# A change to a kernel

A Trainium2 kernel in raw Bass. Each change is traced through the code before it is run; then its result is given, and at the end why.

## The inputs

From the reference program:

~~~python
D_MODEL = 1024
BATCH = 1
SEQ = 256
DEPTH = 2
MEM_LEN = 256
HEAD_DIM = 64
N_SELF_HEADS = 12
N_KV_HEADS_SWA = 3
N_CROSS_HEADS = 4
SWA_WINDOW = 128
BLOCK = 128
ROPE_THETA = 10000.0
D_FF = 3584
N_EXPERTS = 8
TOP_K = 2
RMS_EPS = 1e-6
N_MIXERS = 2
MAX_START = 4096
SELF_W = N_SELF_HEADS * HEAD_DIM
KV_W_SWA = N_KV_HEADS_SWA * HEAD_DIM
CROSS_W = N_CROSS_HEADS * HEAD_DIM
IN_W_SWA = SELF_W + 2 * KV_W_SWA + CROSS_W
IN_W_SB = 3 * SELF_W + CROSS_W
MIX_W = SELF_W + CROSS_W
kernel_name = "hybrid_swa_stickbreak_memx_moe"
_drawn_inputs = setup_inputs
def setup_inputs(seed: int = 0) -> dict:
    key = jax.random.key(seed)
    ks = jax.random.split(key, 32)
    f32 = jnp.float32
    def nrm(k, shape, fan_in):
        return jax.random.normal(k, shape, f32) * (fan_in ** -0.5)
    def gain(k):
        return 1.0 + 0.05 * jax.random.normal(k, (D_MODEL,), f32)
    x = jax.random.normal(ks[0], (BATCH, SEQ, D_MODEL), f32)
    mem = jax.random.normal(ks[1], (BATCH, MEM_LEN, D_MODEL), f32)
    start = jax.random.randint(ks[2], (BATCH, 1), 0, MAX_START, dtype=jnp.int32)
    positions = start + jnp.arange(SEQ, dtype=jnp.int32)[None, :]
    return {
        "x": x,
        "mem": mem,
        "positions": positions,
        "l0_attn_pre_g": gain(ks[3]),
        "l0_mem_g": gain(ks[4]),
        "l0_w_in": nrm(ks[5], (D_MODEL, IN_W_SWA), D_MODEL),
        "l0_w_mem_kv": nrm(ks[6], (D_MODEL, 2 * CROSS_W), D_MODEL),
        "l0_sinks": 0.5 * jax.random.normal(ks[7], (N_SELF_HEADS,), f32),
        "l0_w_out": nrm(ks[8], (MIX_W, D_MODEL), MIX_W),
        "l0_attn_post_g": gain(ks[9]),
        "l0_ffn_pre_g": gain(ks[10]),
        "l0_w_gate": nrm(ks[11], (D_MODEL, D_FF), D_MODEL),
        "l0_w_up": nrm(ks[12], (D_MODEL, D_FF), D_MODEL),
        "l0_w_down": nrm(ks[13], (D_FF, D_MODEL), D_FF),
        "l0_ffn_post_g": gain(ks[14]),
        "l1_attn_pre_g": gain(ks[15]),
        "l1_mem_g": gain(ks[16]),
        "l1_w_in": nrm(ks[17], (D_MODEL, IN_W_SB), D_MODEL),
        "l1_w_mem_kv": nrm(ks[18], (D_MODEL, 2 * CROSS_W), D_MODEL),
        "l1_w_out": nrm(ks[19], (MIX_W, D_MODEL), MIX_W),
        "l1_attn_post_g": gain(ks[20]),
        "l1_ffn_pre_g": gain(ks[21]),
        "l1_w_router": nrm(ks[22], (D_MODEL, N_EXPERTS), D_MODEL),
        "l1_w_gate": nrm(ks[23], (N_EXPERTS, D_MODEL, D_FF), D_MODEL),
        "l1_w_up": nrm(ks[24], (N_EXPERTS, D_MODEL, D_FF), D_MODEL),
        "l1_w_down": nrm(ks[25], (N_EXPERTS, D_FF, D_MODEL), D_FF),
        "l1_ffn_post_g": gain(ks[26]),
    }
def setup_inputs(seed=0):
    import zlib
    import numpy as np
    out = dict(_drawn_inputs(seed))
    spreads = {}
    factors = {'l1_mem_g': 8.0}
    for name, (base, spread) in spreads.items():
        noise = np.random.default_rng([zlib.crc32(name.encode()), seed]).standard_normal(out[name].shape)
        drawn = base * np.exp(spread * noise) if base else spread * noise
        out[name] = __import__('jax').numpy.asarray(drawn.astype(out[name].dtype))
    for name, factor in factors.items():
        out[name] = (out[name] * factor).astype(out[name].dtype)
    return out
~~~

## The kernel

This version passes the check below. Parts that the changes do not touch are left out, as marked.

~~~python
from contextlib import ExitStack
import concourse.bass as bass
from concourse import mybir
P = 128
D = 1024
KD = D // P
S = 256
NT = S // P
HD = 64
NH = 12
NKV = 3
NC = 4
# ... lines 13 to 18 left out
NE = 8
CAP = 96
# ... lines 21 to 53 left out
U32 = mybir.dt.uint32
NORMS = ["l0_mem_g", "l0_attn_pre_g", "l0_attn_post_g", "l0_ffn_pre_g", "l1_mem_g", "l0_ffn_post_g",
         "l1_attn_pre_g", "l1_attn_post_g", "l1_ffn_pre_g", "l1_ffn_post_g"]
# ... lines 57 to 64 stand in the diff
PAIR_BEFORE = {p: PAIRS[n - 2] for n, p in enumerate(PAIRS) if n >= 2}
MIX1 = (6, 4)
STORES = (((0, D),), ((0, D // 2), (D // 2, D)))
G = 32
NGRP = CAP // G
# ... lines 70 to 73 left out
class Banks:
# ... lines 75 to 77 left out
        self.at = {}
# ... lines 79 to 81 left out
        self.at[label] = (bank, n + 1)
        return self.drained[bank], n
    def full(self, label):
        bank, n = self.at[label]
        return self.filled[bank], n
    def empty(self, label):
        bank, n = self.at[label]
        return self.drained[bank], n
    def full_sem(self, label):
        return self.filled[self.at[label][0]]
    def empty_sem(self, label):
        return self.drained[self.at[label][0]]
def trunk(nc, t):
    with ExitStack() as ctx:
        def sb(name, shape, dt=F32):
            return ctx.enter_context(nc.sbuf_tensor(name, shape, dt))
        def sem(name):
            return ctx.enter_context(nc.semaphore(name))
# ... lines 100 to 108 left out
        hres = sb("hres", [P, NT, D])
# ... lines 110 to 112 left out
        xn = sb("xn", [P, NT, D])
        reg_a = sb("reg_a", [P, 2 * D])
        reg_b = sb("reg_b", [P, 2 * D])
        with ExitStack() as low:
            mixT = low.enter_context(nc.sbuf_tensor("mixT", [P, KD, S], F32))
        mixT_r = sb("mixT_r", [P, KD, S], F32R)
        gains = sb("gains", [P, NG, D])
        with ExitStack() as low:
            work = low.enter_context(nc.sbuf_tensor("work", [P, 5632], F32))
        sb("work_below", [P, 5632])
        ident = sb("ident", [P, P])
# ... lines 124 to 127 left out
        iota_s = sb("iota_s", [P, P])
        iota_i = work[:, 0:P].bitcast(I32)
        before = work[:, P:2 * P]
# ... lines 131 to 138 left out
        sinks = sb("sinks", [P, NH])
        nsinks = sb("nsinks", [P, NH])
        mhalf = sb("mhalf", [P, 1])
# ... lines 142 to 154 stand in the diff
        mask2 = sb("mask2", [P, NT, 2, NE])
        chosen = sb("chosen", [P, NT, NE])
# ... lines 157 to 159 left out
        rank = sb("rank", [P, NT, NE])
# ... lines 161 to 181 left out
        psum = ctx.enter_context(nc.psum_tensor("psum", [P, 8, 512], F32))
        memT = reg_a[:, :].rearrange("p (k s) -> p k s", k=KD)
        xT = reg_b[:, :].rearrange("p (k s) -> p k s", k=KD)
# ... lines 185 to 209 left out
        picked = picked_flat.rearrange("p (g k s) -> p g k s", g=NGRP, k=KD)
# ... lines 211 to 214 left out
        pick = work[:, 2560:2816].rearrange("p (t s) -> p t s", t=NT)
# ... lines 216 to 220 left out
        pickT = mixT_r[:, 0:3, :].rearrange("p n (t s) -> p n t s", t=NT)
        LAST_SLOTS = ((0, 0, CAP, 0), (0, CAP, P, 0), (1, 0, 2 * G, G), (1, 2 * G, P, G))
# ... lines 223 to 229 stand in the diff
        ys = nc.dram_tensor("ys", (SLOTS + P, D), F32, kind="Internal").ap()
        table = nc.dram_tensor("table", (NJ * P, 4), I32, kind="Internal").ap()
# ... lines 232 to 239 left out
        def bank(b, lo=0, hi=512):
            return psum[:, b, lo:hi]
# ... lines 242 to 249 left out
        small_in = sem("small_in")
        gain_row_in, ones_ok = [sem(f"gain_row{i}_in") for i in range(2)], sem("ones_ok")
        row_hi, row_lo = sem("row_hi"), sem("row_lo")
        gain_in = [sem(f"gain{i}_in") for i in range(NG)]
        consts, ident_ok = sem("consts"), sem("ident_ok")
        summed, rstd_ok, scaled, added = sem("summed"), sem("rstd_ok"), sem("scaled"), sem("added")
        act_chain, dve_chain, pool_chain = sem("act_chain"), sem("dve_chain"), sem("pool_chain")
        angles, sines = sem("angles"), sem("sines")
        roped = sem("roped")
        max_ok, norm_ok = sem("max_ok"), sem("norm_ok")
# ... lines 260 to 273 stand in the diff
        zeros_ok, cleared, pick_last_ok = sem("zeros_ok"), sem("cleared"), sem("pick_last_ok")
        parts_in = [sem(f"parts{tt}_in") for tt in range(NT)]
        whole_in = [sem(f"whole{tt}_in") for tt in range(NT)]
        end_squared, end_gained = sem("end_squared"), sem("end_gained")
# ... lines 278 to 283 left out
        bk = Banks(filled, drained)
# ... lines 285 to 306 left out
        for kind, b, half in pieces:
# ... lines 308 to 353 left out
        cut1_free = {}
# ... lines 355 to 381 left out
        def _(pe):
# ... lines 383 to 396 left out
            def begin(label, b):
                s, n = bk.fill(label, b)
                if n > 0:
                    pe.wait_ge(s, n)
            def end(ins, label):
# ... lines 402 to 408 stand in the diff
                        for c in range(4):
                            k = 4 * hf + c
                            ins = pe.transpose(bank(banks[2 * tt + hf], c * P, (c + 1) * P),
                                               src[:, tt, k * P:(k + 1) * P], ident[:, :])
                        end(ins, label)
            def turned(tag, tt=None):
                for u in range(NT):
                    if tt in (None, u):
                        for hf in range(2):
                            pe.wait_ge(*bk.empty((tag, u, hf)))
            def memory_kv(layer, srcT, banks):
# ... lines 420 to 422 left out
                for half in range(2):
                    w.landed(half)
                    for tt in range(NT):
                        pe.wait_ge(*bk.empty(("mem0T", tt, half)))
# ... lines 427 to 496 left out
            def scores(u, layer, i, tt, q, k, keys):
                lo, hi = keys
                masked = layer == 0 and i < NKV
                K = hi - lo
# ... lines 501 to 802 left out
            def drained_all(*labels):
                for label in labels:
                    pe.wait_ge(*bk.empty(label))
# ... lines 806 to 809 left out
            drained_all(("qcT", 1), ("kmT", 1), ("vm", 1))
# ... lines 811 to 816 left out
            drained_all(("q", 2), ("k", 2))
# ... lines 818 to 827 left out
            drained_all(("v1b", 0), ("v1b", 1))
            stick_weigh(4, 4)
            stick_weigh(5, 5)
            drained_all(("q", 0), ("k", 0))
# ... lines 832 to 836 left out
            drained_all(("v1a", 0), ("v1a", 1))
            stick_weigh(0, 4)
            stick_weigh(1, 5)
            drained_all(("q", 1), ("k", 1))
            stick_scores(2)
            stick_scores(3)
            def mix_part1(tt, hf, ks):
                label = ("mix", 1, tt, hf)
                if tt == 0 and ks[0] == 0:
                    begin(label, MIX1[tt] + hf)
                for k in ks:
                    if k < 6 or hf == 0:
                        i, c = 10 + 2 * (k // 4) + hf, k % 4
                    else:
                        i, c = CUT1 - 1, k % 2
                    wait_cut1(i)
                    w = cut1_at(i, 2 if i >= CUT1 - 2 else 4)
                    ins = thrice(bank(MIX1[tt] + hf), mix1(k, slice(tt * P, (tt + 1) * P)),
                                 [y[:, c, :] for y in w], k == (0, 4)[tt], k == 3)
# ... lines 856 to 868 stand in the diff
            mix_part1(0, 0, (4, 5, 6, 7))
            ins = mix_part1(1, 0, (4, 5, 6, 7))
            ins.then_inc(used, 1)
            n_used[0] += 1
            cut1_free[12] = (used, n_used[0])
# ... lines 874 to 885 left out
            for hf in range(2):
                mix_part1(1, hf, (0, 1))
            mix_late(1)
            def keep_running(n):
                pe.wait_ge(drained[1], bk.count[1])
# ... lines 891 to 925 stand in the diff
            pe.matmul(bank(5, 0, NE), before_b[:, :], chosen_b[:, 0, :], start=True, stop=True)
            pe.matmul(bank(5, NE, 2 * NE), ones_b[:, :], chosen_b[:, 0, :], start=True, stop=False)
            pe.matmul(bank(5, NE, 2 * NE), before_b[:, :], chosen_b[:, 1, :], start=False, stop=True)
            pe.matmul(bank(5, 2 * NE, 3 * NE), ones_b[:, :], chosen_b[:, 0, :], start=True, stop=False)
            ins = pe.matmul(bank(5, 2 * NE, 3 * NE), ones_b[:, :], chosen_b[:, 1, :], start=False, stop=True)
            end(ins, ("rank",))
# ... lines 932 to 943 stand in the diff
                pe.wait_ge(drained[b], bk.count[b])
            def expert_job(j, last, second_half=None):
# ... lines 946 to 1030 left out
        def _(act):
# ... lines 1032 to 1036 left out
            def copy(label, out, src, scale=None):
                act.wait_ge(*bk.full(label))
                act.activation(out, src, ACT.Copy, scale=1.0 if scale is None else scale)\
                    .then_inc(bk.empty_sem(label), 1)
            def square_sum(norm, tt, out, src):
                act.activation(out, src, ACT.Square, accum_out=ssq[:, norm, tt:tt + 1]).then_inc(summed, 1)
# ... lines 1043 to 1047 left out
            def exps(u, i, layer, nk):
                K = nk * P
# ... lines 1050 to 1055 left out
                for b in range(2):
                    for s2 in range(2):
                        h = 2 * s2 + b
                        ins = act.activation(probs[:, u % 2, b, s2, 0:K], bank(2 * (u % 2) + b, s2 * K, (s2 + 1) * K),
                                             ACT.Exp, scale=SCALE, bias=nmax[:, u, h:h + 1],
                                             accum_out=psum_e[:, u, h:h + 1])
# ... lines 1062 to 1157 left out
            def pre_norm(norm, tt, n_added):
                act.wait_ge(added, n_added + tt + 1)
                square_sum(norm, tt, (spare if norm == FPRE1 else xn)[:, tt, :], hres[:, tt, :])
# ... lines 1161 to 1217 left out
            def soft_high_in(p):
                for b in range(2):
                    act.wait_ge(*bk.empty(("z", p, b)))
                    act.activation(soft_hi[:, p % 2, b], soft[:, p % 2, b], ACT.Copy).then_inc(soft_high, 1)
            def stick_exp(p):
                for b in range(2):
                    act.wait_ge(*bk.full(("zc", p, b)))
                if p in PAIR_BEFORE:
                    act.wait_ge(*bk.full(("os", PAIR_BEFORE[p])))
                for b in range(2):
                    ins = act.activation(stick[:, p % 2, b, :], bank(2 * (p % 2) + b, 0, 384), ACT.Exp)
                    ins.then_inc(bk.empty_sem(("zc", p, b)), 1)
# ... lines 1230 to 1274 left out
            cut_high1st(14)
            stick_exp(2)
# ... lines 1277 to 1314 stand in the diff
                def gate(blk):
                    w = FB_E[blk] // QUAD
# ... lines 1317 to 1319 left out
                    act.activation(act_e[:, 0:NGRP * w].rearrange("p (g c) -> p g c", g=NGRP),
                                   psum[:, 0:NGRP, 0:w], ACT.Silu).then_inc(gate_out, 1)
                gate(0)
                gate(1)
                if last:
# ... lines 1325 to 1333 left out
                    for tt in range(NT):
                        act.wait_ge(whole_in[tt], 16)
                        act.activation(psum[:, 2 + 2 * tt:4 + 2 * tt, :].rearrange("p a b -> p (a b)"), part0[:, tt, :],
                                       ACT.Copy).then_inc(below_ok, 1)
# ... lines 1338 to 1348 left out
                act.activation(y_sb[0:G, 512:1024], psum[3 * G:4 * G, 6, :], ACT.Copy).then_inc(y_low_ok, 1)
                act.activation(y_sb[0:CAP, 0:512], psum[0:CAP, 6, :], ACT.Copy,
                               scale=gate_of[0:CAP, bass.ds(j, 1)]).then_inc(y_out, 1)
# ... lines 1352 to 1358 left out
            for tt in range(NT):
                act.wait_ge(back_full, tt + 1)
                for hf in range(2):
                    if hf == 1:
                        act.wait_ge(end_gained, 2 * tt + 1)
                    act.activation(spare[:, tt, hf * 512:(hf + 1) * 512], bank(2 + 2 * tt + hf), ACT.Square,
                                   scale=D ** -0.5, accum_out=ssq2[:, tt, hf:hf + 1]).then_inc(end_squared, 1)
        @block.vector
        def _(dve):
# ... lines 1368 to 1372 left out
            def copy(label, out, src, scale=None):
                dve.wait_ge(*bk.full(label))
                ins = dve.tensor_copy(out, src) if scale is None else \
                    dve.tensor_scalar(out, src, scale, None, ALU.mult)
                ins.then_inc(bk.empty_sem(label), 1)
            def inverse_rms(norm, tt):
                dve.wait_ge(rstd_ok, NORM_COUNT[norm, tt])
            def gain_here(norm, tt):
                if tt == 0:
                    dve.wait_ge(gain_in[norm % NG], 16 * (norm // NG))
            def scale_rows(norm, tt, out, src):
                gain_here(norm, tt)
                inverse_rms(norm, tt)
# ... lines 1386 to 1392 stand in the diff
                    copy(label, dst[:, 4:8, tt * P:(tt + 1) * P],
# ... lines 1394 to 1400 stand in the diff
            def post_norm(norm, tt, labels, out):
                at = bk.at[labels + (tt, 0)][0]
                gain_here(norm, tt)
                dve.wait_ge(summed, NORM_COUNT[norm, tt])
                add_normed(norm, tt, out, psum[:, at:at + 2, :].rearrange("p a b -> p (a b)"))
                for hf in range(2):
                    dve.sem_inc(bk.empty_sem(labels + (tt, hf)), 1)
            def pre_norm(norm, tt, src):
                scale_rows(norm, tt, xn[:, tt, :], src[:, tt, :])
            def row_max(u, layer, i, tt, nk):
                K = nk * P
                for b in range(2):
                    dve.wait_ge(*bk.full(("s", u, b)))
                src = psum[:, 2 * (u % 2):2 * (u % 2) + 2, 0:2 * K].rearrange("p b (h k) -> p b h k", h=2)
# ... lines 1415 to 1420 left out
                else:
                    dve.tensor_scalar(nmax[:, u, :], nmax[:, u, :], -SCALE, None, ALU.mult).then_inc(max_ok, 1)
            def normalise(u, layer, i, nk):
                for b in range(2):
                    dve.wait_ge(*bk.empty(("s", u, b)))
# ... lines 1426 to 1450 left out
            def lower_part(label, out, src, high):
                n_part[0] += 1
                dve.wait_ge(part_hi, n_part[0])
                dve.tensor_tensor(out, src, high.bitcast(F32), ALU.subtract).then_inc(bk.empty_sem(label), 1)
            def cut_rest(m, n, count):
                dve.wait_ge(hi_ok, count)
                dve.tensor_tensor(w_lo[:, m % CUT, :], raw[:, n % RAW, :],
                                  w_hi[:, m % CUT, :].bitcast(F32), ALU.subtract).then_inc(lo_ok, 1)
# ... lines 1459 to 1464 left out
            def cut_rest_in(i):
                dve.wait_ge(hi_ok, i + 1)
                hi, lo = cut0_parts(i)
                dve.tensor_tensor(lo, cut0_raw(i), hi.bitcast(F32), ALU.subtract).then_inc(lo_ok, 1)
            def scale_first(norm, src):
                b = bk.at["gain", norm, 0][0]
                for hf in range(2):
                    dve.wait_ge(*bk.full(("gain", norm, hf)))
                for tt in range(NT):
                    inverse_rms(norm, tt)
# ... lines 1475 to 1481 stand in the diff
            dve.tensor_tensor(row_parts[1], gains[0:1, PRE0, :], row_parts[0].bitcast(F32), ALU.subtract)\
                .then_inc(row_lo, 1)
            scale_first(MEM0, memb)
            drain_turned("mem0T", memT)
            scale_first(PRE0, hres)
# ... lines 1487 to 1490 left out
            cut_rest_in(2)
            dve.wait_ge(small_in, 16 * 3)
# ... lines 1493 to 1498 stand in the diff
            a, n = rope_s[:, 0, :, :], rope_s[:, 1, :, :]
            link(dve.tensor_scalar(n, a, 1.0 / TWO_PI, ROUND, ALU.mult, ALU.add))
            link(dve.tensor_scalar(n, n, -ROUND, None, ALU.add))
            for part in (TP1, TP2, TP3):
                link(dve.scalar_tensor_tensor(out=a, in0=n, scalar=-part, in1=a, op0=ALU.mult, op1=ALU.add))
# ... lines 1504 to 1513 left out
            for n, (tag, tt) in enumerate(ROPE):
# ... lines 1515 to 1520 left out
                dve.wait_ge(*bk.full(label))
# ... lines 1522 to 1528 left out
                ins.then_inc(bk.empty_sem(label), 1)
                dve.wait_ge(*bk.empty(label))
                if tag == "b":
                    dve.wait_ge(*bk.full(("qT", "a", tt)))
# ... lines 1533 to 1593 left out
            def softplus(p):
                x = soft[:, p % 2, :, :]
                dve.wait_ge(soft_a, PAIR_COUNT[p])
                for b in range(2):
                    dve.scalar_tensor_tensor(out=x[:, b, :], in0=bank(2 * (p % 2) + b, 0, 384), scalar=0.0,
                                             in1=x[:, b, :], op0=ALU.max, op1=ALU.add)\
                        .then_inc(bk.empty_sem(("z", p, b)), 1)
# ... lines 1601 to 1649 left out
            soft_low_in(2)
            soft_low_in(3)
            cut_rest1st(13)
# ... lines 1653 to 1685 stand in the diff
                link(dve.max(top_v[:, tt, :], logits))
                dve.max_index(top_i[:, tt, :], top_v[:, tt, :], logits).then_inc(bk.empty_sem(("logits", tt)), 1)
            dve.wait_ge(*bk.empty(("logits", 0)))
            dve.wait_ge(*bk.empty(("logits", 1)))
# ... lines 1690 to 1695 left out
            dve.wait_ge(*bk.full(("rank",)))
            dve.scalar_tensor_tensor(out=rank[:, :, :], in0=bank(5, 0, NT * NE).rearrange("p (t e) -> p t e", t=NT),
                                     scalar=1.0, in1=chosen[:, :, :], op0=ALU.add, op1=ALU.mult)\
# ... lines 1699 to 1710 stand in the diff
            dve.wait_ge(*bk.empty(("rank",)))
            link(dve.tensor_scalar(slot_of[:, :, :], rank[:, :, :], -1.0, None, ALU.add))
            link(dve.tensor_scalar(over[:, 1, :], over[:, 0, :], float(CAP), None, ALU.is_gt))
            link(dve.scalar_tensor_tensor(out=over[:, 3, :], in0=over[:, 0, :], scalar=float(2 * CAP),
                                          in1=over[:, 1, :], op0=ALU.is_gt, op1=ALU.add))
            link(dve.tensor_tensor_scan(over[:, 2, :], ones[:, 0:NE], over[:, 3, :], 0.0, ALU.mult, ALU.add))
            for c in range(2):
                dve.tensor_scalar(job_f[:, MAX_OVER + c:MAX_OVER + c + 1], over[:, 2, NE - 1:NE], float(NE - c), None,
                                  ALU.add)
            link(dve.tensor_tensor(over_sel[:, :, :], over[:, 2, :].unsqueeze(1).to_broadcast((P, MAX_OVER, NE)),
# ... lines 1721 to 1728 stand in the diff
            link(dve.reciprocal(gate2[:, :, 2:3], gate2[:, :, 2:3]))
            link(dve.tensor_tensor(gate2[:, :, 3:4], gate2[:, :, 1:2], gate2[:, :, 2:3], ALU.mult))
            dve.tensor_copy(entry[:, :, :, 2:3].bitcast(F32), gate2[:, :, 2:4].unsqueeze(3))
            dve.wait_ge(slots_ok, 1)
            for tt in range(NT):
                for c in range(2):
                    ins = dve.scalar_tensor_tensor(out=junk8[:, 0:NE], in0=slot_of[:, tt, :], scalar=1.0,
                                                   in1=mask2[:, tt, c, :], op0=ALU.mult, op1=ALU.mult,
# ... lines 1737 to 1742 stand in the diff
                    x = hid_e[:, 0:NGRP * w]
                    if blk == 1:
# ... lines 1745 to 1747 left out
                    dve.tensor_tensor(x.rearrange("p (g c r) -> p g c r", g=NGRP, r=G),
                                      act_e[:, 0:NGRP * w].rearrange("p (g r c) -> p g c r", g=NGRP, r=G),
                                      psum[:, NGRP:2 * NGRP, 0:w].rearrange("p g (r c) -> p g c r", r=G),
                                      ALU.mult).then_inc(up_out, 1)
# ... lines 1752 to 1755 left out
                if not last:
                    dve.wait_ge(rows_in, 16 * NGRP * j + 16 * NGRP)
# ... lines 1758 to 1781 left out
                dve.tensor_scalar(y_sb[0:CAP, 512:1024], y_sb[0:CAP, 512:1024], gate_of[0:CAP, bass.ds(j, 1)], None,
                                  ALU.mult).then_inc(y_rows, 1)
# ... lines 1784 to 1791 left out
            def end_gain(tt, hf):
                if hf == 1:
                    dve.wait_ge(back_full, tt + 1)
                else:
                    dve.wait_ge(end_squared, 2 * tt + 1)
                cs = slice(hf * 512, (hf + 1) * 512)
                dve.tensor_tensor(part1[:, tt, cs], bank(2 + 2 * tt + hf), gains[:, FPOST1 % NG, cs], ALU.mult)\
                    .then_inc(end_gained, 1)
            def end_rows(tt):
                inverse_rms(FPOST1, tt)
                dve.wait_ge(end_gained, 2 * tt + 2)
                for lo, hi in STORES[tt]:
                    dve.scalar_tensor_tensor(out=hres[:, tt, lo:hi], in0=part1[:, tt, lo:hi],
                                             scalar=rstd[:, FPOST1, tt:tt + 1], in1=hres[:, tt, lo:hi],
                                             op0=ALU.mult, op1=ALU.add).then_inc(added, 1)
# ... lines 1807 to 1812 left out
        def _(pool):
# ... lines 1814 to 1818 left out
            def load_gain(n):
                g = t[NORMS[n]].rearrange("(a d) -> a d", a=1).to_broadcast((P, D))
                pool.dma_start(gains[:, n % NG, :], g).then_inc(gain_in[n % NG], 16)
# ... lines 1822 to 1825 left out
            def inverse_rms(norm, tt):
                x = rstd[:, norm, tt:tt + 1]
                if (norm, tt) in BY_HALVES:
                    n, first, second = BY_HALVES[norm, tt]
                    pool.wait_ge(*first)
                    pool.wait_ge(*second)
                    link(pool.tensor_scalar(x, ssq2[:, n, 0:1], ssq2[:, n, 1:2], EPS, ALU.add, ALU.add))
                    pool.tensor_tensor(x, x, mhalf[:, 0:1], ALU.pow).then_inc(rstd_ok, 1)
                    return
                pool.wait_ge(summed, NORM_COUNT[norm, tt])
# ... lines 1836 to 1842 stand in the diff
            where(ident, 0, ALU.not_equal, 1.0, -1, 1).then_inc(ident_ok, 1)
            for tt in range(NT):
                inverse_rms(MEM0, tt)
# ... lines 1846 to 1874 left out
            def expert_rows():
# ... lines 1876 to 1900 left out
                pool.wait_ge(*bk.full(("pre-gather", 1)))
# ... lines 1902 to 1919 left out
                link(pool.tensor_copy(token_f.unsqueeze(2), table_q[:, :, 0:1]))
                link(pool.tensor_scalar(token_f, token_f, float(QUAD), None, ALU.mult))
                link(pool.tensor_scalar(token_f, token_f, quad, None, ALU.add))
# ... lines 1923 to 1928 stand in the diff
                pool.wait_ge(cleared, 16 * (SLOTS // P))
                with pool.Fori(0, n_jobs - 1) as j:
                    pool.wait_ge(picked_ok, j + 1)
                    pool.tensor_copy(token_q, token_f[:, bass.ds(QUAD * j + QUAD, NGRP)]).then_inc(index_ok, 1)
# ... lines 1933 to 1945 left out
                    pool.indirect_dma_start(
                        out=ys, out_offset=bass.IndirectOffsetOnAxis(ap=give_i[0:CAP, 0:1], axis=0),
                        in_=y_sb[0:CAP, :], in_offset=None).then_inc(moved, 16)
# ... lines 1949 to 1952 left out
            for norm, tt in NORM_ORDER:
                if norm not in (MEM0, PRE0):
                    inverse_rms(norm, tt)
                if (norm, tt) == (PRE0, NT - 1):
                    pool.wait_ge(roped, len(ROPE))
                    for u in range(NT):
                        pool.wait_ge(*bk.full(("qT", "b", u)))
# ... lines 1960 to 1972 stand in the diff
            for tt in range(NT):
                sp.dma_start(memb[:, tt, :], t["mem"][0, tt * P:(tt + 1) * P, :]).then_inc(mem_in[tt], 16)
            def load(n, src):
                _, c, w = src.shape
                sp.dma_start(raw_at(n, c, w), src).then_inc(raw_full[n % RAW], 16)
            def clear_rows():
                sp.wait_ge(zeros_ok, 1)
                for q in range(SLOTS // P):
                    sp.dma_start(ys[q * P:(q + 1) * P, :], zeros).then_inc(cleared, 16)
# ... lines 1982 to 1989 left out
            for tt in range(NT):
                sp.dma_start(hres[:, tt, :], t["x"][0, tt * P:(tt + 1) * P, :]).then_inc(x_in[tt], 16)
            for n, src in enumerate(loads[2:RAW], 2):
                load(n, src)
            with nc.allow_non_contiguous_dma(reason="256 positions and 12 sinks"):
                sp.dma_start(pos_i[:, :], t["positions"].rearrange("a (t p) -> p (a t)", p=P)).then_inc(small_in, 16)
# ... lines 1996 to 2001 stand in the diff
                sp.wait_ge(*free_after[n - RAW])
                load(n, src)
            def expert_load(e, x):
                sp.dma_start(x.dest(), x.source(e)).then_inc(x.landed, 16)
            mixed_last = bk.full(("mix", 1, 1, 1))
            for m, x in enumerate(job_pieces):
                if under[m] >= 0:
                    sp.wait_ge(eaten, under[m] + 1)
                elif x.at + x.width <= RAW * PW:
                    sp.wait_ge(*free_after[PRE - RAW + (x.at + x.width - 1) // PW])
                else:
                    sp.wait_ge(*mixed_last)
                expert_load(0, x)
            with sp.Fori(1, NE) as j:
                for m, x in enumerate(job_pieces):
                    sp.wait_ge(eaten, NJP * j + (under[m] + 1))
                    expert_load(j, x)
            sp.wait_ge(tables_ok, 1)
            n_jobs = sp.value_load(job_i[0:1, MAX_OVER:MAX_OVER + 1], min_val=NE, max_val=MAX_JOBS)
            with sp.If(n_jobs > NE):
                with sp.Fori(NE, n_jobs) as j:
                    e = sp.value_load(job_i[0:1, bass.ds(j - NE, 1)], min_val=0, max_val=NE - 1)
                    for m, x in enumerate(job_pieces):
                        sp.wait_ge(eaten, NJP * j + (under[m] + 1))
                        expert_load(e, x)
            sp.wait_ge(moved, 16 * (n_jobs - 1) + TABLED)
            for tt in range(NT):
                sp.dma_start(part0[:, tt, :], ys[tt * P:(tt + 1) * P, :]).then_inc(parts_in[tt], 16)
            n_stored = 0
            for tt in range(NT):
                for lo, hi in STORES[tt]:
                    n_stored += 1
                    sp.wait_ge(added, 6 + n_stored)
                    sp.dma_start(t["out"][0, tt * P:(tt + 1) * P, lo:hi], hres[:, tt, lo:hi]).then_inc(stored, 16)
            sp.wait_ge(stored, 16 * n_stored)
# ... lines 2037 to 2054 left out
~~~

## The check

Each version is built for the chip and then run in the instruction-level simulator with its race detector on. The run must end, and the outputs must be finite and agree with the reference within bounds. A version can fail by a data race, a semaphore race, a deadlock, NaN or inf, wrong values, a read of memory that it has not written, or a refusal by the build. The simulator fills memory that was never written with NaN and refuses most reads of bytes that still belong to an earlier tile. The race detector takes semaphore waits and drains, with what follows from them, as order. Queue order serves between TensorE's matmuls and transposes, except in the row-tile case below; on another engine it does not order a compute instruction's write after an earlier compute instruction's read, whatever the distance. It also counts as data races, when nothing orders them, two engines on one PSUM bank and 32-partition quadrant, reads included; two matmuls from different row tiles of one tiling mode into one bank and quadrant; and two Pool instructions in which different Q7 cores both read or both write the same 16 partitions, the cores being counted from each operand's start partition. A wait on an engine's compute instruction covers its earlier compute instructions. Most reads of SBUF or PSUM bytes last written under another tensor's name are refused, padding included.

## Change 1, to the kernel above

~~~diff
--- before.py
+++ after.py
@@ -57,8 +57,9 @@
 MEM0, PRE0, POST0, FPRE0, MEM1, FPOST0, PRE1, POST1, FPRE1, FPOST1 = range(len(NORMS))
 NORM_ORDER = [(MEM0, 0), (MEM0, 1), (PRE0, 0), (PRE0, 1), (POST0, 0), (FPRE0, 0), (POST0, 1), (FPRE0, 1),
               (MEM1, 0), (MEM1, 1), (FPOST0, 0), (PRE1, 0), (FPOST0, 1), (PRE1, 1),
-              (POST1, 0), (FPRE1, 0), (POST1, 1), (FPRE1, 1), (FPOST1, 0), (FPOST1, 1)]
+              (POST1, 0), (POST1, 1), (FPRE1, 0), (FPRE1, 1), (FPOST1, 0), (FPOST1, 1)]
 NORM_COUNT = {x: n + 1 for n, x in enumerate(NORM_ORDER)}
+SCALED_COUNT = {x: n + 1 for n, x in enumerate(y for y in NORM_ORDER if y[0] != FPRE1)}
 NG = 2
 PAIRS = (4, 5, 0, 1, 2, 3)
 PAIR_COUNT = {p: n + 1 for n, p in enumerate(PAIRS)}
@@ -142,13 +143,15 @@
         halfpi = sb("halfpi", [P, 1])
         ssq = sb("ssq", [P, len(NORMS), NT])
         rstd = sb("rstd", [P, len(NORMS), NT])
-        ssq2 = sb("ssq2", [P, 3, 2])
+        ssq2 = sb("ssq2", [P, 5, 2])
         NU = 2 * (NKV + 1) * NT
         nmax = sb("nmax", [P, NU, 4])
         psum_e = sb("psum_e", [P, NU, 4])
         esink = sb("esink", [P, NU, 4])
         recip = sb("recip", [P, NU, 4])
         wr = sb("wr", [P, KD, NE])
+        wr_gain = sb("wr_gain", [P, KD])
+        row_gain = sb("row_gain", [P, KD])
         top_v = sb("top_v", [P, NT, 8])
         top_i = sb("top_i", [P, NT, 8], U32)
         gate2 = sb("gate2", [P, NT, 4])
@@ -223,7 +226,6 @@
         zeros = xn[:, 0, :]
         y_sb = work[:, 4096:5120]
         part0, part1 = xn, memb
-        rows = mixT[:, :, :].rearrange("p (t a) s -> p t (a s)", t=NT)
         spare = reg_a[:, :].rearrange("p (t d) -> p t d", t=NT)
         xs = nc.dram_tensor("xs", (S, D), F32, kind="Internal").ap()
         xs_q = xs.rearrange("s (j m) -> (s j) m", j=QUAD)
@@ -260,14 +262,16 @@
         soft_a, soft_b, soft_high = sem("soft_a"), sem("soft_b"), sem("soft_high")
         silu_ok = sem("silu_ok")
         ranked = sem("ranked")
-        half_added, half_ok = sem("half_added"), sem("half_ok")
+        half_added = sem("half_added")
         half_gained = sem("half_gained")
         gap_ok, gexp_ok, chosen_ok, tables_ok = sem("gap_ok"), sem("gexp_ok"), sem("chosen_ok"), sem("tables_ok")
         pick_ok = sem("pick_ok")
         silu1_ok = sem("silu1_ok")
         stored = sem("stored")
         slots_ok = sem("slots_ok")
-        rows_ok, gap_raw, scaled_rows = sem("rows_ok"), sem("gap_raw"), sem("scaled_rows")
+        gap_raw, scaled_rows = sem("gap_raw"), sem("scaled_rows")
+        half_squared, whole_squared, wr_ok = sem("half_squared"), sem("whole_squared"), sem("wr_ok")
+        gains_in = sem("gains_in")
         rows_out, blank_ok, entries_ok = sem("rows_out"), sem("blank_ok"), sem("entries_ok")
         moved, table_back, table_ok = sem("moved"), sem("table_back"), sem("table_ok")
         rows_in, index_ok = sem("rows_in"), sem("index_ok")
@@ -402,7 +406,7 @@
                 ins.then_inc(bk.full_sem(label), 1)
             def turn(norm, tag, banks, tiles=range(NT), src=xn):
                 for tt in tiles:
-                    pe.wait_ge(scaled, NORM_COUNT[norm, tt])
+                    pe.wait_ge(scaled, SCALED_COUNT[norm, tt])
                     for hf in range(2):
                         label = (tag, tt, hf)
                         begin(label, banks[2 * tt + hf])
@@ -856,13 +860,10 @@
                 return ins
             drained_all(*[("o", u[0]) for u in UNITS1], ("os", 4), ("os", 5), ("os", 0), ("os", 1))
             def mix_late(tt):
-                for k in (2, 3):
-                    drained_all(("os", k))
-                    for hf in range(2):
-                        ins = mix_part1(tt, hf, (k,))
-                        if k == 3:
-                            end(ins, ("mix", 1, tt, hf))
-                            cut1_free[10 + hf] = bk.full(("mix", 1, tt, hf))
+                drained_all(("os", 2), ("os", 3))
+                for hf in range(2):
+                    end(mix_part1(tt, hf, (2, 3)), ("mix", 1, tt, hf))
+                    cut1_free[10 + hf] = bk.full(("mix", 1, tt, hf))
             begin(("mix", 1, 1, 0), MIX1[1])
             for hf in range(2):
                 mix_part1(0, hf, (0, 1))
@@ -891,35 +892,38 @@
                 for _ in range(n):
                     pe.matmul(bank(1), h_hi[:, 0, 0:P], h_hi[:, 1, :],
                               start=True, stop=True, skip_group_check=True)
-            keep_running(2)
-            pe.wait_ge(small_in, 16 * 3)
-            def router_rows(tt, b):
-                for k in range(KD):
-                    if k % 4 == 0:
-                        pe.wait_ge(*bk.empty(("f1T", tt, k // 4)))
-                    if k == 0:
-                        begin(("logits", tt), b)
+            def router_rows(tt, b, half):
+                pe.wait_ge(*bk.empty(("f1T", tt, half)))
+                if half == 0:
+                    begin(("logits", tt), b)
+                for k in range(4 * half, 4 * half + 4):
                     ins = pe.matmul(bank(b, 0, 12 * NE).rearrange("p (n e) -> p n e", e=NE),
                                     xT[:, k, tt * P:(tt + 1) * P],
                                     wr[:, k, :].unsqueeze(1).to_broadcast((P, 12, NE)),
                                     start=(k == 0), stop=(k == KD - 1))
-                end(ins, ("logits", tt))
-            turn(FPRE1, "f1T", (2, 3), [0])
-            keep_running(5)
-            router_rows(0, 2)
-            keep_running(3)
-            for hf in range(2):
-                if hf == 0:
-                    pe.wait_ge(half_ok, 1)
+                if half == 1:
+                    end(ins, ("logits", tt))
+            def turn_rows(tt, hf, b):
+                if (tt, hf) == (1, 0):
+                    pe.wait_ge(half_added, 1)
                 else:
-                    pe.wait_ge(scaled, NORM_COUNT[FPRE1, 1])
-                label = ("f1T", 1, hf)
-                begin(label, 6 + hf)
+                    pe.wait_ge(added, 5 + tt)
+                label = ("f1T", tt, hf)
+                begin(label, b)
                 for c in range(4):
                     k = 4 * hf + c
-                    ins = pe.transpose(bank(6 + hf, c * P, (c + 1) * P), xn[:, 1, k * P:(k + 1) * P], ident[:, :])
+                    ins = pe.transpose(bank(b, c * P, (c + 1) * P), hres[:, tt, k * P:(k + 1) * P], ident[:, :])
                 end(ins, label)
-            router_rows(1, 0)
+            for hf in range(2):
+                turn_rows(0, hf, 2 + hf)
+            keep_running(3)
+            pe.wait_ge(wr_ok, 1)
+            router_rows(0, 2, 0)
+            turn_rows(1, 0, 6)
+            turn_rows(1, 1, 7)
+            router_rows(0, 2, 1)
+            router_rows(1, 0, 0)
+            router_rows(1, 0, 1)
             keep_running(4)
             pe.wait_ge(chosen_ok, 1)
             begin(("rank",), 5)
@@ -932,12 +936,12 @@
             keep_running(3)
             pe.wait_ge(pick_ok, 1)
             for hf in range(2):
-                pe.wait_ge(rows_ok, 2 * NT - 1 + hf)
                 begin(("pre-gather", hf), 4 + hf)
                 for c in range(4):
                     k = 4 * hf + c
                     for tt in range(NT):
-                        ins = pe.matmul(bank(4 + hf, c * CAP, (c + 1) * CAP), rows[:, tt, k * P:(k + 1) * P],
+                        ins = pe.matmul(bank(4 + hf, c * CAP, (c + 1) * CAP),
+                                        hres[:, tt, :].rearrange("p (m c) -> p c m", c=KD)[:, k, :],
                                         pick[:, tt, 0:CAP], start=(tt == 0), stop=(tt == NT - 1))
                 end(ins, ("pre-gather", hf))
             for b in (0, 1, 2, 3, 4, 6, 7):
@@ -1277,38 +1281,36 @@
             stick_exp(3)
             stick_out(2)
             stick_out(3)
-            def drain_rows(tt):
-                for hf in range(2):
-                    label = ("f1T", tt, hf)
-                    copy(label, xT[:, 4 * hf:4 * hf + 4, tt * P:(tt + 1) * P],
-                         bank(bk.at[label][0]).rearrange("p (c s) -> p c s", c=4))
+            def drain_rows(tt, hf):
+                label = ("f1T", tt, hf)
+                copy(label, xT[:, 4 * hf:4 * hf + 4, tt * P:(tt + 1) * P],
+                     bank(bk.at[label][0]).rearrange("p (c s) -> p c s", c=4))
+            def square_half(n, tt, hf, src, ok):
+                cs = slice(hf * 512, (hf + 1) * 512)
+                act.activation(spare[:, tt, cs], src, ACT.Square, scale=D ** -0.5,
+                               accum_out=ssq2[:, n, hf:hf + 1]).then_inc(ok, 1)
             post_norm(POST1, 0, ("mix", 1), spare)
-            pre_norm(FPRE1, 0, 4)
-            def lay_out_rows(tt, hf):
-                act.wait_ge(rstd_ok, NORM_COUNT[FPRE1, tt])
-                cs = slice(hf * KD // 2, (hf + 1) * KD // 2)
-                act.activation(rows[:, tt, :].rearrange("p (c m) -> p c m", c=KD)[:, cs, :],
-                               xn[:, tt, :].rearrange("p (m c) -> p c m", c=KD)[:, cs, :], ACT.Copy,
-                               scale=rstd[:, FPRE1, tt:tt + 1]).then_inc(rows_ok, 1)
-            at = bk.at["mix", 1, 1, 0][0]
+            act.wait_ge(added, 5)
+            square_half(3, 0, 0, hres[:, 0, 0:512], whole_squared)
             for hf in range(2):
                 act.wait_ge(*bk.full(("mix", 1, 1, hf)))
-            square_sum(POST1, 1, spare[:, 1, :], psum[:, at:at + 2, :].rearrange("p a b -> p (a b)"))
-            drain_rows(0)
-            lay_out_rows(0, 0)
-            pre_norm(FPRE1, 1, 4)
-            drain_rows(1)
-            lay_out_rows(0, 1)
-            lay_out_rows(1, 0)
-            lay_out_rows(1, 1)
-            for tt in range(NT):
-                act.wait_ge(rows_ok, 2 * NT)
-                act.activation(xn[:, tt, :], xn[:, tt, :], ACT.Copy, scale=rstd[:, FPRE1, tt:tt + 1])\
-                    .then_inc(scaled_rows, 1)
+                square_half(2, 1, hf, bank(bk.at["mix", 1, 1, hf][0]), half_squared)
+            drain_rows(0, 1)
+            square_half(3, 0, 1, hres[:, 0, 512:1024], whole_squared)
+            drain_rows(1, 0)
+            for hf in range(2):
+                act.wait_ge(half_squared, hf + 1)
+                act.wait_ge(*((half_added, 1) if hf == 0 else (added, 6)))
+                square_half(4, 1, hf, hres[:, 1, hf * 512:(hf + 1) * 512], whole_squared)
             act.wait_ge(gap_ok, 1)
             act.activation(gate2[:, :, 1:2], gate2[:, :, 0:1], ACT.Exp).then_inc(gexp_ok, 1)
-            copy(("pre-gather", 0), picked.rearrange("p g k s -> p k g s")[:, 0:4],
-                 bank(4, 0, 4 * CAP).rearrange("p (k g s) -> p k g s", k=4, g=NGRP))
+            act.wait_ge(*bk.full(("pre-gather", 0)))
+            for k in range(4):
+                ins = act.activation(picked[:, :, k, :],
+                                     bank(4, k * CAP, (k + 1) * CAP).rearrange("p (g s) -> p g s", g=NGRP),
+                                     ACT.Copy, scale=row_gain[:, k:k + 1])
+            ins.then_inc(bk.empty_sem(("pre-gather", 0)), 1)
+            act.wait_ge(*bk.empty(("pre-gather", 0)))
             act.sem_inc(picked_ok, 1)
             act.sem_inc(y_out, 1)
             def expert_job(j, last):
@@ -1386,7 +1388,7 @@
                 ins = dve.scalar_tensor_tensor(out=out, in0=src, scalar=rstd[:, norm, tt:tt + 1],
                                                in1=gains[:, norm % NG, :], op0=ALU.mult, op1=ALU.mult)
                 ins.then_inc(scaled, 1)
-                dve.wait_ge(scaled, NORM_COUNT[norm, tt])
+                dve.wait_ge(scaled, SCALED_COUNT[norm, tt])
             def drain_turned(tag, dst, tiles=range(NT)):
                 for tt in tiles:
                     label = (tag, tt, 1)
@@ -1394,7 +1396,7 @@
                          bank(bk.at[label][0]).rearrange("p (c s) -> p c s", c=4))
             def add_normed(norm, tt, out, src):
                 dve.tensor_tensor(out[:, tt, :], src, gains[:, norm % NG, :], ALU.mult).then_inc(scaled, 1)
-                dve.wait_ge(scaled, NORM_COUNT[norm, tt])
+                dve.wait_ge(scaled, SCALED_COUNT[norm, tt])
                 inverse_rms(norm, tt)
                 dve.scalar_tensor_tensor(out=hres[:, tt, :], in0=out[:, tt, :], scalar=rstd[:, norm, tt:tt + 1],
                                          in1=hres[:, tt, :], op0=ALU.mult, op1=ALU.add).then_inc(added, 1)
@@ -1475,7 +1477,7 @@
                     dve.scalar_tensor_tensor(out=xn[:, tt, :], in0=src[:, tt, :], scalar=rstd[:, norm, tt:tt + 1],
                                              in1=psum[:, b:b + 2, :].rearrange("p a b -> p (a b)"), op0=ALU.mult,
                                              op1=ALU.mult).then_inc(scaled, 1)
-                dve.wait_ge(scaled, NORM_COUNT[norm, NT - 1])
+                dve.wait_ge(scaled, SCALED_COUNT[norm, NT - 1])
                 for hf in range(2):
                     dve.sem_inc(bk.empty_sem(("gain", norm, hf)), 1)
             dve.wait_ge(row_hi, 2)
@@ -1493,6 +1495,9 @@
             dve.wait_ge(consts, 1)
             link(dve.tensor_copy(pos_f[:, :], pos_i[:, :]))
             dve.tensor_scalar(nsinks[:, :], sinks[:, :], -1.0, None, ALU.mult)
+            dve.wait_ge(gains_in, 16 * 2)
+            dve.tensor_tensor(wr[:, :, :], wr[:, :, :], wr_gain[:, :].unsqueeze(2).to_broadcast((P, KD, NE)), ALU.mult)\
+                .then_inc(wr_ok, 1)
             for tt in range(NT):
                 ins = dve.tensor_scalar(rope_s[:, 0, tt, :], invf[:, :], pos_f[:, tt:tt + 1], None, ALU.mult)
             link(ins)
@@ -1653,33 +1658,27 @@
             cut_rest1st(14)
             stick_low(2)
             stick_low(3)
-            def gain_rows(norm, tt, n_added):
-                gain_here(norm, tt)
-                dve.wait_ge(added, n_added + tt + 1)
-                dve.tensor_tensor(xn[:, tt, :], hres[:, tt, :], gains[:, norm % NG, :], ALU.mult).then_inc(scaled, 1)
-                dve.wait_ge(scaled, NORM_COUNT[norm, tt])
+            def drain_rows(tt, hf):
+                label = ("f1T", tt, hf)
+                copy(label, xT[:, 4 * hf:4 * hf + 4, tt * P:(tt + 1) * P],
+                     bank(bk.at[label][0]).rearrange("p (c s) -> p c s", c=4))
             post_norm(POST1, 0, ("mix", 1), xn)
-            gain_rows(FPRE1, 0, 4)
-            at = bk.at["mix", 1, 1, 0][0]
-            dve.wait_ge(summed, NORM_COUNT[POST1, 1])
-            for hf, ok in enumerate((half_gained, scaled)):
-                cs = slice(hf * D // 2, (hf + 1) * D // 2)
-                dve.tensor_tensor(xn[:, 1, cs], psum[:, at + hf, :], gains[:, POST1 % NG, cs], ALU.mult).then_inc(ok, 1)
+            halves = [slice(hf * D // 2, (hf + 1) * D // 2) for hf in range(2)]
+            for hf, (cs, ok) in enumerate(zip(halves, (half_gained, scaled))):
+                dve.wait_ge(half_squared, hf + 1)
+                dve.tensor_tensor(xn[:, 1, cs], bank(bk.at["mix", 1, 1, hf][0]), gains[:, POST1 % NG, cs], ALU.mult)\
+                    .then_inc(ok, 1)
+            drain_rows(0, 0)
             dve.wait_ge(half_gained, 1)
             inverse_rms(POST1, 1)
-            halves = [slice(hf * D // 2, (hf + 1) * D // 2) for hf in range(2)]
             for hf, cs in enumerate(halves):
                 if hf == 1:
-                    dve.wait_ge(scaled, NORM_COUNT[POST1, 1])
+                    dve.wait_ge(scaled, SCALED_COUNT[POST1, 1])
                 dve.sem_inc(bk.empty_sem(("mix", 1, 1, hf)), 1)
                 dve.scalar_tensor_tensor(out=hres[:, 1, cs], in0=xn[:, 1, cs], scalar=rstd[:, POST1, 1:2],
                                          in1=hres[:, 1, cs], op0=ALU.mult, op1=ALU.add)\
                     .then_inc(half_added if hf == 0 else added, 1)
-            for hf, cs in enumerate(halves):
-                dve.wait_ge(*((half_added, 1) if hf == 0 else (added, 6)))
-                dve.tensor_tensor(xn[:, 1, cs], hres[:, 1, cs], gains[:, FPRE1 % NG, cs], ALU.mult)\
-                    .then_inc(half_ok if hf == 0 else scaled, 1)
-            dve.wait_ge(scaled, NORM_COUNT[FPRE1, 1])
+            drain_rows(1, 1)
             for tt in range(NT):
                 dve.wait_ge(*bk.full(("logits", tt)))
                 logits = bank(bk.at["logits", tt][0], 0, NE)
@@ -1699,12 +1698,12 @@
                 .then_inc(ranked, 1)
             dve.wait_ge(ranked, 1)
             for tt in range(NT):
-                ins = dve.tensor_scalar(pick[:, tt, :], iota_s[:, :], rank[:, tt, 0:1], -1.0, ALU.subtract,
-                                        ALU.is_equal)
+                inverse_rms(FPRE1, tt)
+                ins = dve.tensor_scalar(pick[:, tt, 0:CAP], iota_s[:, 1:CAP + 1], rank[:, tt, 0:1],
+                                        rstd[:, FPRE1, tt:tt + 1], ALU.is_equal, ALU.mult)
             ins.then_inc(pick_ok, 1)
             dve.tensor_copy(over[:, 0, :], bank(5, 2 * NE, 3 * NE)).then_inc(bk.empty_sem(("rank",)), 1)
             dve.tensor_tensor(gate2[:, :, 0:1], top_v[:, :, 1:2], top_v[:, :, 0:1], ALU.subtract).then_inc(gap_raw, 1)
-            inverse_rms(FPRE1, NT - 1)
             dve.wait_ge(gap_raw, 1)
             dve.tensor_tensor(gate2[:, :, 0:1], gate2[:, :, 0:1], rstd[:, FPRE1, :].unsqueeze(2), ALU.mult)\
                 .then_inc(gap_ok, 1)
@@ -1721,8 +1720,11 @@
                                    iota_s[:, 0:MAX_OVER].unsqueeze(2).to_broadcast((P, MAX_OVER, NE)), ALU.is_le))
             link(dve.tensor_reduce(job_f[:, 0:MAX_OVER], over_sel[:, :, :], AX.X, ALU.add))
             dve.tensor_copy(job_i[:, :], job_f[:, :]).then_inc(tables_ok, 1)
-            copy(("pre-gather", 1), picked.rearrange("p g k s -> p k g s")[:, 4:8],
-                 bank(5, 0, 4 * CAP).rearrange("p (k g s) -> p k g s", k=4, g=NGRP))
+            dve.wait_ge(*bk.full(("pre-gather", 1)))
+            dve.tensor_tensor(picked.rearrange("p g k s -> p k g s")[:, 4:8],
+                              bank(5, 0, 4 * CAP).rearrange("p (k g s) -> p k g s", k=4, g=NGRP),
+                              row_gain[:, 4:8].unsqueeze(2).unsqueeze(3).to_broadcast((P, 4, NGRP, G)), ALU.mult)\
+                .then_inc(bk.empty_sem(("pre-gather", 1)), 1)
             dve.sem_inc(y_mid, 1)
             dve.wait_ge(gexp_ok, 1)
             link(dve.tensor_scalar(gate2[:, :, 2:3], gate2[:, :, 1:2], 1.0, None, ALU.add))
@@ -1737,6 +1739,11 @@
                                                    accum_out=row_f[:, tt, c:c + 1])
                     link(ins)
             dve.tensor_copy(row_i[:, :, :], row_f[:, :, :]).then_inc(entries_ok, 1)
+            gain_here(FPRE1, 0)
+            for tt in range(NT):
+                dve.scalar_tensor_tensor(out=xn[:, tt, :], in0=hres[:, tt, :], scalar=rstd[:, FPRE1, tt:tt + 1],
+                                         in1=gains[:, FPRE1 % NG, :], op0=ALU.mult, op1=ALU.mult)\
+                    .then_inc(scaled_rows, 1)
             def expert_job(j, last):
                 def hidden(blk):
                     w = FB_E[blk] // QUAD
@@ -1836,7 +1843,10 @@
                 link(pool.tensor_scalar(x, ssq[:, norm, tt:tt + 1], 1.0 / D, EPS, ALU.mult, ALU.add))
                 pool.tensor_tensor(x, x, mhalf[:, 0:1], ALU.pow).then_inc(rstd_ok, 1)
             BY_HALVES = {(FPOST1, 0): (0, (end_squared, 1), (end_squared, 2)),
-                         (FPOST1, 1): (1, (end_squared, 3), (end_squared, 4))}
+                         (FPOST1, 1): (1, (end_squared, 3), (end_squared, 4)),
+                         (POST1, 1): (2, (half_squared, 1), (half_squared, 2)),
+                         (FPRE1, 0): (3, (whole_squared, 1), (whole_squared, 2)),
+                         (FPRE1, 1): (4, (whole_squared, 3), (whole_squared, 4))}
             pool.memset(ones[:, :], 1.0).then_inc(ones_ok, 1)
             pool.memset(mhalf[:, :], -0.5)
             link(pool.memset(ident[:, :], 0.0))
@@ -1923,6 +1933,10 @@
                 pool.tensor_copy(goal_of[:, :].unsqueeze(2), table_in[:, :, 1:2])
                 link(pool.tensor_copy(gate_of[:, :].unsqueeze(2), table_in[:, :, 2:3].bitcast(F32)))
                 pool.sem_inc(table_ok, 1)
+                for u in range(NT):
+                    pool.wait_ge(scaled_rows, u + 1)
+                    pool.dma_start(xs[u * P:(u + 1) * P, :], xn[:, u, :]).then_inc(rows_out, 16)
+                load_gain(POST1 + NG)
                 pool.wait_ge(rows_out, 16 * NT)
                 pool.wait_ge(tables_ok, 1)
                 n_jobs = pool.value_load(job_i[0:1, MAX_OVER:MAX_OVER + 1], min_val=NE, max_val=MAX_JOBS)
@@ -1960,13 +1974,9 @@
                     pool.memset(zeros, 0.0).then_inc(zeros_ok, 1)
                     load_gain(MEM0 + NG)
                 if tt == NT - 1 and norm + NG < len(NORMS) and norm not in (MEM0, POST1):
-                    pool.wait_ge(scaled, NORM_COUNT[norm, tt])
+                    pool.wait_ge(scaled, SCALED_COUNT[norm, tt])
                     load_gain(norm + NG)
                 if (norm, tt) == (FPRE1, NT - 1):
-                    for u in range(NT):
-                        pool.wait_ge(scaled_rows, u + 1)
-                        pool.dma_start(xs[u * P:(u + 1) * P, :], xn[:, u, :]).then_inc(rows_out, 16)
-                    load_gain(POST1 + NG)
                     expert_rows()
         @block.sync
         def _(sp):
@@ -1996,6 +2006,8 @@
                 sp.dma_start(sinks[:, :], t["l0_sinks"].rearrange("(a h) -> a h", a=1).to_broadcast((P, NH)))\
                     .then_inc(small_in, 16)
                 sp.dma_start(wr[:, :, :], t["l1_w_router"].rearrange("(k p) e -> p k e", p=P)).then_inc(small_in, 16)
+                sp.dma_start(row_gain[:, :], t[NORMS[FPRE1]].rearrange("(p k) -> p k", k=KD)).then_inc(gains_in, 16)
+                sp.dma_start(wr_gain[:, :], t[NORMS[FPRE1]].rearrange("(k p) -> p k", p=P)).then_inc(gains_in, 16)
             for n, src in enumerate(loads[RAW:], RAW):
                 if n == FFN0 + 2:
                     clear_rows()
~~~

### Trace

1. Hunks in order.
- `NORM_ORDER` swaps (FPRE1,0) with (POST1,1); `SCALED_COUNT` omits FPRE1.
- `ssq2` grows to 5 rows; `wr_gain` and `row_gain`, [128,8] each, are new.
- The `rows` view of `mixT` goes.
- Semaphores: `half_ok` and `rows_ok` out; `half_squared`, `whole_squared`, `wr_ok`, `gains_in` in.
- `turn` waits on `SCALED_COUNT`.
- `mix_late` does k=2,3 together per half (banks 4, 5).
- PE: `turn_rows` transposes `hres` into banks 2, 3, 6, 7; `router_rows` is split in halves (banks 2, 0).
- Pre-gather reads `hres` with stride 8.
- ACT: squares by halves, two drains, scaled `picked` copies.
- DVE: `wr` scaled in place, two drains, `pick` carrying rstd, gained pre-gather half, `xn` rows written late.
- Pool: three new `BY_HALVES` entries, the xs store moved inside `expert_rows`.
- SP: two gain loads.

2. Counts on `scaled`. Fourteen increments come before POST1; (POST1,0) makes 15 in `add_normed`, and the hf=1 half of (POST1,1) makes 16. `SCALED_COUNT` gives 15 and 16. Does Pool look up a missing FPRE1 key? `norm + NG < len(NORMS)` is 10 < 10 for FPRE1, false and evaluated before the wait; FPOST1 gives 11. No KeyError.

3. Counts on `rstd_ok`: POST1 15, 16; FPRE1 17, 18. Pool issues in that order. `summed` ends at 15 with (POST1,0), and later norms take the `BY_HALVES` branch, so no wait asks for 16. ACT increments `half_squared` 1, 2 and `whole_squared` 1 (0,0), 2 (0,1), 3, 4 (tile 1). These match the pairs in `BY_HALVES`, and each semaphore has one incrementing engine. Both halves use `scale=D ** -0.5`, so their sum plus EPS is the mean square plus EPS.

4. Cycle search.
- ACT: post_norm(POST1,0), `added` 5, square (3,0,0), full mix(1,1,0/1), both half squares, drain (0,1), square (3,0,1), drain (1,0), tile 1 squares.
- DVE: post_norm, `half_squared` 1 and 2, drain (0,0), rstd 16, hres halves, drain (1,1), logits.
- PE: mix_late(1), transposes (0,0), (0,1) after `added` 5, `wr_ok`, router(0, half 0), transpose (1,0) after `half_added`, (1,1) after `added` 6, router(0, half 1), router(1).

The DVE wait for full f1T(0,0) needs only `added` 5, already given. PE's router half 0 needs that drain, then `half_added`, which needs rstd 16, which needs only the half squares. ACT's drain (1,0) comes after (3,0,1). DVE's drain (1,1) follows `added` 6. Every edge points backwards, so there is no cycle. `mix_late` now waits for both ("os",2) and ("os",3); only matmuls into banks 4 and 5 used to stand between those waits, and neither feeds an os drain.

5. Bank sharing. Mix(1,1) occupies banks 4 and 5. ACT squares bank 4 after full(…,0), while PE may write bank 5: different banks. DVE reads bank 4 after `half_squared` 1 and bank 5 after 2, so ACT is already out of each. f1T(0,0) fills bank 2, DVE drains it, then `begin(("logits", 0), 2)` waits for that drain. Banks 6 and 7 were tile 0's mix, and `begin` waits for the release. Logits 0 stays open in bank 2 across transposes in banks 6 and 7; a start flag clears bits only in its own bank, as PSUM (Partial Sum Buffer) of the Trainium skill states, so k=4 still accumulates. Each drained semaphore's increments are separated by the next fill's wait.

6. Same-engine overwrites. `spare[:, 0]` was written by post_norm; ACT then waits `added` 5, after DVE saw `summed` 15. `spare[:, 1, cs]` is rewritten by (4,1,hf) after `act.wait_ge(half_squared, hf + 1)`. DVE writes `xn` late; its last reads were the hres updates behind `added` 5 and 6, and full(logits,1) follows PE's waits on both. That covers write after read.

7. Does an earlier write hit bytes still read? `spare[:, 1, 0:512]` and `xn[:, 1, 0:512]` are now written once hf=0 of the mix is full, while hf=1 matmuls may still read their operands. Formerly both halves were awaited. The places of `mix1` and `cut1_at` are left out. Tile 0's norm already writes `spare[:, 0]` and `xn[:, 0]` during tile 1's matmuls, which argues against operands there but does not settle row 1. This stays open.

8. Router arithmetic. `wr_gain[p,k]` = g[128k+p], matching wr's "(k p) e -> p k e". DVE has waited `small_in` 48 and then waits `gains_in` 32 before the in-place multiply; PE waits `wr_ok`. hresᵀ·(g·wr) equals the former (hres·g)ᵀ·wr. The strided load lies inside `allow_non_contiguous_dma`.

9. Pre-gather arithmetic. Slice k of `hres` takes features 8m+k, and `row_gain[m,k]` = g[8m+k]: aligned. `pick` compares iota 1..96 with rank; column s matches s+1, as the old difference of -1 did, and rank 0 matches none. The second operation multiplies by rstd, after `inverse_rms(FPRE1, tt)`. So picked = hres·rstd·g. Old width was 128 and new is 96; the printed matmul reads 0:CAP. Another reader of columns 96..127, or one wanting plain ones, would have to be in left-out lines; the last job has its own `pick_last_ok`.

10. Operand legality. ACT's Copy with a [P,1] scale appears with `gate_of`. DVE's product uses three free dims with one PSUM input, and its broadcast is [4,3,32] with zero steps. `row_gain` reaches ACT through DVE's `gains_in` wait, `wr_ok`, PE and full(pre-gather,0). Four activations and one increment on the last: the wait covers the earlier ones, and `picked_ok` rises only after `act.wait_ge(*bk.empty(("pre-gather", 0)))`.

11. xs rows. DVE writes `xn` = hres·rstd·g after `gain_here(FPRE1, 0)` (64 on slot 0). Pool waits `scaled_rows` u+1, stores, then loads FPOST1's gain into slot 1. POST1's slot-1 reads precede `scaled_rows` on DVE. Gathers follow `rows_out` 32. DVE before this point needs `slots_ok` and `gexp_ok`. ACT gives the latter; the former's place is left out, but Pool's new wait stands after the table work, so it cannot hold back `entries_ok`. SP overwrites `xn` as part0 only after `moved`, which follows `rows_out`. `hres` is rewritten in `end_rows`, long after PE's reads.

12. Growth is about 80 bytes per partition and two semaphores net. No total can be formed, and the growth is small.

13. Weighing: no printed line fails. What remains is hidden aliasing under the first half of (POST1,1) and hidden users of `pick`. The riskiest new access is the late `xn` write with its xs store, closed by full(logits,1) before it and `pool.wait_ge(scaled_rows, u + 1)` after it. The forecast is a pass, with a data race as the leading alternative.

Verdict before the run: it passes the check (chance of passing: 80 in 100).

### Result

The version passed the check. It also gave the right result on a Trainium2 chip.

## Why change 1 passed

A near version failed with a data race:

~~~text
PsumBankConflict: PSUM bank conflict (core 0): Activation READ(psum) and the earlier DVE READ(psum) both use PSUM bank 4, partitions 0-31, and nothing orders them: the earlier instruction is DVE instruction #299 and engine Activation is only synchronized with DVE instructions through #298.
Prior Instruction I-9253 : DVE TensorTensor wait:S[bank4_filled]>=33 out=[dt.float32@xn_set+1024:[[2048, 128], [1, 512]]] in=[dt.float32@psum_set+2048:[[4096, 128], [1, 512]], dt.float32@gains_set+1024:[[2048, 128], [1, 512]]] op=AluOpType.mult  update:S[half_gained]++1
[cut]
~~~

From that version to this one (the hunks that bear on the fault; 4 others are left out):

~~~diff
--- before.py
+++ after.py
@@ -1664,5 +1666,5 @@
             halves = [slice(hf * D // 2, (hf + 1) * D // 2) for hf in range(2)]
             for hf, (cs, ok) in enumerate(zip(halves, (half_gained, scaled))):
-                dve.wait_ge(*bk.full(("mix", 1, 1, hf)))
+                dve.wait_ge(half_squared, hf + 1)
                 dve.tensor_tensor(xn[:, 1, cs], bank(bk.at["mix", 1, 1, hf][0]), gains[:, POST1 % NG, cs], ALU.mult)\
                     .then_inc(ok, 1)
~~~

The easiest place to break was PSUM bank 4, which holds `("mix", 1, 1, 0)` and has two readers. ACT squares it in `square_half(2, 1, hf, ...)`, and DVE multiplies it by the gain into `xn[:, 1, cs]`. In the near version both waited only for `bk.full(("mix", 1, 1, hf))`, so PE's fill ordered each reader after PE but not the readers against each other. The message prints that DVE instruction, `wait:S[bank4_filled]>=33` with update `half_gained`, against an Activation read of bank 4. The Activation instruction itself is cut; it is likely the square of half 0.

Here DVE runs `dve.wait_ge(half_squared, hf + 1)`, and ACT's square raises that semaphore on completion. DVE's read of bank 4 therefore follows ACT's, and bank 5 is handled alike at value 2. The fill is still implied, since ACT waited for it first. The removed kernel had the same order through `dve.wait_ge(summed, NORM_COUNT[POST1, 1])`, raised by `square_sum`.

The rule, that two engines on one bank and 32-partition quadrant need an order even when both read, comes from the check and the message. The Trainium skill's PSUM page agrees: colliding reads raise `PSUM_COLLISION` and mostly return wrong data. The near version on a chip: not run.

The trace in hindsight. Step 5 decided it: "DVE reads bank 4 after `half_squared` 1 and bank 5 after 2, so ACT is already out of each." Step 4 is false in "only matmuls into banks 4 and 5": `mix_late(tt)` uses `MIX1[tt] + hf`, so tile 0 means banks 6 and 7; step 1's "(banks 4, 5)" has the same gap. The conclusion about the os waits does not depend on it. Step 7 rested on the left-out `mix1` and `cut1_at`; the pass settles that doubt for the simulator's race detector. Step 9's left-out users of `pick` and step 11's unseen place of `slots_ok` caused no failure in this run. The recounts hold: `scaled` 15 and 16, `rstd_ok` 15 to 18, gain wait 64, 80 bytes, two semaphores net.

To carry over. When a whole-tile reduction over PSUM is split into halves and its old semaphore goes, check that the second engine reading each bank waits for the first reader's completion, because a shared wait on the bank's fill does not order two readers.
